# A change to a kernel

A Trainium2 kernel in Tile. Each change is traced through the code before it is run; then its result is given, and at the end why.

## The inputs

From the reference program:

~~~python
D_MODEL = 1024
BATCH = 1
SEQ = 256
DEPTH = 1
N_BRANCH = 4
BRANCH_WIDTH = 512
RWKV_HEADS = 8
RWKV_HEAD_DIM = BRANCH_WIDTH // RWKV_HEADS
RWKV_DECAY_RANK = 64
RWKV_ICL_RANK = 64
RWKV_VALUE_RANK = 32
RWKV_GATE_RANK = 128
RWKV_LNX_EPS = 64e-5
HGRN_HEADS = 4
HGRN_HEAD_DIM = BRANCH_WIDTH // HGRN_HEADS
MLSTM_HEADS = 4
MLSTM_HEAD_DIM = BRANCH_WIDTH // MLSTM_HEADS
CHUNK = 64
LRU_BLOCKS = 8
LRU_BLOCK_DIM = BRANCH_WIDTH // LRU_BLOCKS
LRU_C = 8.0
CONV_WIDTH = 4
N_EXPERTS = 32
TOP_K = 4
D_EXPERT = 1024
SWIGLU_LIMIT = 7.0
SWIGLU_ALPHA = 1.702
EXPERT_BLOCK = 128
D_PLE = 256
LN_EPS = 1e-5
NORM_EPS = 1e-6
DEEPNORM_ALPHA = (2 * DEPTH) ** 0.25
DEEPNORM_BETA = (8 * DEPTH) ** -0.25
RWKV_SPLITS = (BRANCH_WIDTH, BRANCH_WIDTH, BRANCH_WIDTH, RWKV_DECAY_RANK, RWKV_ICL_RANK, RWKV_GATE_RANK)
RWKV_COLS = 3 * BRANCH_WIDTH + RWKV_DECAY_RANK + RWKV_ICL_RANK + RWKV_GATE_RANK
HGRN_COLS = 4 * BRANCH_WIDTH
MLSTM_COLS = 4 * BRANCH_WIDTH + 2 * MLSTM_HEADS
~~~

The reference program's inputs, by name, type and shape:

~~~text
x: float32 [1, 256, 1024]
p: float32 [1, 1, 256, 256]
w_in_first: float32 [1024, 11016]
w_in_rest: float32 [0, 1024, 11048]
rwkv_mu: float32 [1, 1792]
rwkv_w0: float32 [1, 512]
rwkv_w2: float32 [1, 64, 512]
rwkv_a0: float32 [1, 512]
rwkv_a2: float32 [1, 64, 512]
rwkv_v0: float32 [0, 512]
rwkv_v2: float32 [0, 32, 512]
rwkv_g2: float32 [1, 128, 512]
rwkv_k_k: float32 [1, 512]
rwkv_k_a: float32 [1, 512]
rwkv_r_k: float32 [1, 8, 64]
rwkv_lnx_g: float32 [1, 512]
rwkv_lnx_b: float32 [1, 512]
hgrn_lower_bounds: float32 [1, 512]
hgrn_norm_w: float32 [1, 512]
mlstm_conv_w: float32 [1, 4, 1024]
mlstm_conv_b: float32 [1, 1024]
mlstm_i_bias: float32 [1, 4]
mlstm_f_bias: float32 [1, 4]
mlstm_norm_w: float32 [1, 512]
lru_conv_w: float32 [1, 4, 512]
lru_conv_b: float32 [1, 512]
lru_wx: float32 [1, 8, 64, 64]
lru_bx: float32 [1, 8, 64]
lru_wa: float32 [1, 8, 64, 64]
lru_ba: float32 [1, 8, 64]
lru_lambda: float32 [1, 512]
w_branch: float32 [1, 4, 512, 1024]
w_out: float32 [1, 1024, 1024]
ln1_g: float32 [1, 1024]
ln1_b: float32 [1, 1024]
router_w: float32 [1, 1024, 32]
router_b: float32 [1, 32]
expert_w_gu: float32 [1, 32, 1024, 2048]
expert_b_gu: float32 [1, 32, 2048]
expert_w_down: float32 [1, 32, 1024, 1024]
expert_b_down: float32 [1, 32, 1024]
ple_gate_w: float32 [1, 1024, 1024]
ple_proj_w: float32 [1, 256, 1024]
ln2_g: float32 [1, 1024]
ln2_b: float32 [1, 1024]
~~~

## The kernel

This version passes the check below. Parts that the changes do not touch are left out, as marked.

~~~python
import math
from contextlib import ExitStack
import numpy as np
import concourse.bass as bass
import concourse.tile as tile
from concourse import mybir
from concourse._compat import with_exitstack
F32 = mybir.dt.float32
F32R = mybir.dt.float32r
I32 = mybir.dt.int32
U32 = mybir.dt.uint32
AF = mybir.ActivationFunctionType
ALU = mybir.AluOpType
AX = mybir.AxisListType
PSUM = bass.MemoryType.PSUM
D = 1024
T = 256
W = 512
NE = 32
KT = D // 128
ALPHA = 2.0 ** 0.25
KAPPA = math.exp(-0.5)
CAP = 64
# ... lines 24 to 29 left out
    def cols(name, o, n=512):
        return [(name + str(i), [(o + 256 * i, 256)], (0, KT)) for i in range(n // 256)]
    def rows(name, o):
        return [(name + str(i), [(o, 512)], (4 * i, 4 * i + 4)) for i in range(2)]
# ... lines 34 to 41 left out
BLOCKS = _blocks()
BLK = {}
# ... lines 44 to 47 left out
WTOT = _o
PCN = [("mu", 14), ("w0", 4), ("a0", 4), ("kk", 4), ("ka", 4), ("rk", 4), ("hlb", 4), ("mcw", 32), ("mcb", 8),
       ("lcw", 16), ("lcb", 4), ("lbx", 4), ("lba", 4), ("lam", 4), ("ib", 1), ("fb", 1), ("l1g", 8), ("l1b", 8), ("rb", 1), ("hnw", 4), ("mnw", 4),
       ("lnxg", 4), ("lnxb", 4)]
PC = {}
# ... lines 53 to 56 left out
NPC = _o
RW = {}
# ... lines 59 to 62 left out
NRW = _o
CN = {}
# ... lines 65 to 69 left out
NCN = _o
KEPT = CN["bones"][0]
LEVELS = (0, 1, 2, 4, 8, 16, 32)
def _constants():
    c = np.zeros((128, NCN), np.float32)
    p = np.arange(128)
    def put(name, v):
        o, n = CN[name]
        c[:, o:o + n] = np.asarray(v, np.float32).reshape(128, n)
# ... lines 79 to 95 left out
    s, t = p[:, None] % 64, np.arange(64)[None, :]
    for i, b in enumerate(LEVELS):
        lv[:, i] = (s // b % 2 == 0) & (t // b == s // b + 1) if b else s == t
    return c, lv.reshape(128, -1)
AGE = 13
class Arena:
    G, B = 32, 2048 // 32
    def __init__(self, t, cols):
        self.t, self.n = t, cols // self.G
        self.used = np.zeros(self.n, bool)
        self.freed = np.zeros(self.n, np.int64)
        self.now, self.live, self.peak, self.tight, self.low = 1, {}, 0, False, False
    def get(self, shape, dt=F32):
        n = int(np.prod(shape[1:]))
        g = -(-n // self.G)
        if g > self.n:
            return None
        w = np.lib.stride_tricks.sliding_window_view(np.where(self.used, 1 << 60, self.freed), g).max(axis=1)
        if not self.tight:
            edge = np.flatnonzero(np.diff(np.concatenate([[True], self.used, [True]]).astype(int)))
            for a, b in edge.reshape(-1, 2):
                w[a:max(a, b - g + 1)] = [(b - a - g if v < self.now - AGE else v + (1 << 30)) for v in w[a:max(a, b - g + 1)]]
        if self.tight:
            B = self.B
            if g >= B:
                w = np.where(np.arange(len(w)) % B, 1 << 60, w)
            else:
                whole = np.repeat(~self.used[:self.n // B * B].reshape(-1, B).any(axis=1), B)
                whole = np.append(whole, np.zeros(self.n - len(whole), bool))
                w = w + np.where(np.lib.stride_tricks.sliding_window_view(whole, g).any(axis=1), 1 << 40, 0)
        if self.low:
            w = np.where(w < 1 << 60, w >> 40 << 40, w) + np.arange(len(w))
        o = int(np.argmin(w))
        if w[o] >= 1 << 60:
            return None
        self.used[o:o + g] = True
        self.peak = max(self.peak, int(self.used.sum()))
        ap = self.t[:shape[0], o * self.G:o * self.G + n]
        if dt != F32:
            ap = ap.bitcast(dt)
        if len(shape) > 2:
            d = " ".join("abcdef"[:len(shape) - 1])
            ap = ap.rearrange("p (%s) -> p %s" % (d, d), **dict(zip("abcdef", shape[1:])))
        self.live[id(ap)] = (o, g, shape, ap)
        return ap
    def blocks(self):
        return int((~self.used[:self.n // self.B * self.B].reshape(-1, self.B).any(axis=1)).sum())
    def free(self, *aps):
        for ap in aps:
            o, g, _, _ = self.live.pop(id(ap))
            self.used[o:o + g] = False
            self.freed[o:o + g] = self.now
            self.now += 1
class Slots:
    def __init__(self, pool, n):
        self.pool, self.idle, self.live = pool, list(range(n)), {}
    def get(self, dt):
        assert self.idle, "no slot"
        i = self.idle.pop(0)
        t = self.pool.tile([128, 2048], dt, name="slot%d" % i, tag="slot%d" % i)
        self.live[id(t)] = i, t
        return t
    def free(self, t):
        self.idle.append(self.live.pop(id(t))[0])
NSLOT = 14
LAG = 1
BY_POOL = ("v2", "hf0", "lx1", "lx3", "lg0", "lg1", "lg2", "lg3", "g1_0", "g1_2")
KEEP = (2, 2, 1)
PLE = (4, 5)
TOGETHER = 3
COLS = 52736 - NSLOT * 2048 - 1024 - 320 - 256
@with_exitstack
def hybrid_kernel(ctx: ExitStack, tc: tile.TileContext, xT, x, w_in, pc_d, rows_d, cn_d, lv_d, wa2, g2, lrub, w_br,
                  w_out, rw_d, w_gu, b_gu, w_dn, b_dn, pT, w_pg, w_pp, out, dbg=None):
    nc = tc.nc
    V, G, S, PE, SY = nc.vector, nc.gpsimd, nc.scalar, nc.tensor, nc.sync
    pool = ctx.enter_context(tc.tile_pool(name="sb", bufs=1))
    ar = Arena(pool.tile([128, COLS], F32, name="arena"), COLS)
    sl = Slots(ctx.enter_context(tc.tile_pool(name="sl", bufs=1)), NSLOT)
    more = []
    late, clock = [], [0]
    def al(shape, dt=F32):
        while True:
            for a in [ar] + [a for a, _ in more]:
                ap = a.get(shape, dt)
                if ap is not None:
                    return ap
            if not late:
                break
            release(late.pop(0)[1])
        t = sl.get(F32)
        more.append((Arena(t, 2048), t))
        return more[-1][0].get(shape, dt)
    def release(ap):
        if id(ap) in ar.live:
            ar.free(ap)
            return
        a, t = next(m for m in more if id(ap) in m[0].live)
        a.free(ap)
        if not a.live:
            more.remove((a, t))
            sl.free(t)
    def fr(*aps):
        for ap in aps:
            release(ap)
    def fr_later(*aps):
        late.extend((clock[0] + LAG, ap) for ap in aps)
    def tick():
        clock[0] += 1
        while late and late[0][0] <= clock[0]:
            release(late.pop(0)[1])
    ohp = ctx.enter_context(tc.tile_pool(name="ohp", bufs=2))
    dram = ctx.enter_context(tc.tile_pool(name="dram", bufs=1, space=bass.MemoryType.DRAM))
    psp = ctx.enter_context(tc.tile_pool(name="ps", bufs=1, space=PSUM))
    ctx.enter_context(tc.manual_schedule())
    banks, bank_of = list(range(8)), {}
    def bank():
        assert banks, "no bank"
        i = banks.pop(0)
        t = psp.tile([128, 512], F32, name="bank%d" % i, tag="bank%d" % i)
        bank_of[id(t)] = i, t
        return t
    def done_with(*ts):
        for t in ts:
            banks.append(bank_of.pop(id(t))[0])
    def flat(a):
        n = len(a.shape) - 1
        return a if n == 1 else a.rearrange({2: "p a b -> p (a b)", 3: "p a b c -> p (a b c)",
                                             4: "p a b c d -> p (a b c d)"}[n])
    def fetch(src, shape, dt=F32):
        t = al(shape, dt)
        SY.dma_start(flat(t) if len(src.shape) == 2 else t, src)
        return t
    def in_slot(t, shape):
        n = int(np.prod(shape[1:]))
        a = t[:, 0:n]
        return a if len(shape) == 2 else a.rearrange("p (a b) -> p a b", a=shape[1])
    xin = al([128, KT, T])
    xh_t, xl_t = sl.get(F32R), sl.get(F32R)
    xh, xl = in_slot(xh_t, [128, KT, T]), in_slot(xl_t, [128, KT, T])
    stream, place, ready = [], {}, {}
    st = {"next": 0, "out": 0, "ahead": 4, "slots": 1, "keep": 3}
    LATE = "br2_3"
    tails = [("dn", e, 512, 1) for e in (NE - 2, NE - 1)]
    def want(key, src, shape):
        stream.append((key, src, shape))
    def pump():
        while st["next"] < len(stream):
            key, src, shape = stream[st["next"]]
            if st["out"] >= st["ahead"]:
                break
            if key in tails:
                if len(sl.idle) < len(tails):
                    break
                for key, _, shape in stream[st["next"]:]:
                    t = sl.get(F32)
                    place[key] = (sl.free, t)
                    ready[key] = in_slot(t, shape)
                for cc, k, n in ((0, 0, 4), (256, 0, 2), (256, 2, 2)):
                    for key, src, _ in stream[st["next"]:]:
                        src = src.rearrange("p (k c) -> p k c", k=4)
                        SY.dma_start(ready[key][:, k:k + n, cc:cc + 256], src[:, k:k + n, cc:cc + 256])
                st["next"] = len(stream)
                break
            spare = ar.blocks() if ar.tight else 0
            if st["slots"] == 0 and spare + len(sl.idle) <= st["keep"]:
                break
            if len(sl.idle) > st["slots"]:
                t = sl.get(F32)
                place[key] = (sl.free, t)
# ... lines 266 to 289 left out
    def drop(key):
        f, t = place.pop(key)
        f(t)
        del ready[key]
        st["out"] -= 1
    def split(src, lo_eng=None):
        n = int(np.prod(src.shape[1:]))
        t = sl.get(F32R)
        hi, lo = t[:, 0:n], t[:, n:2 * n]
        if len(src.shape) == 3:
            hi, lo = (a.rearrange("p (a b) -> p a b", a=src.shape[1]) for a in (hi, lo))
        S.copy(hi, src)
        (lo_eng or V).tensor_sub(lo, src, hi)
        return t, hi, lo
    def mm3(o, a, b, first, last):
        PE.matmul(o, a[0], b[0], start=first, stop=False)
        PE.matmul(o, a[0], b[1], start=False, stop=False)
        PE.matmul(o, a[1], b[0], start=False, stop=last)
    units, posted = [], set()
    def unit(key, pre, mm, post, name=None, need=None):
        units.append((key, pre, mm, post, name, need))
    def want_block(n):
        o, c, k = BLK[n]
        want(n, w_in[:, o:o + k * c], [128, k, c])
# ... lines 314 to 335 left out
        def mm():
            t, hi, lo = v["w"]
            z = v["z"] = mate["z"] if half else bank()
            if mate is not None:
                mate["z"] = z
            o = z[:m, T * (half or 0):T * (half or 0) + T]
            for k in range(KT):
                mm3(o, (hi[:, k], lo[:, k]), (xh[:, k], xl[:, k]), k == 0, k == KT - 1)
            sl.free(t)
        def post():
            if half == 0:
                return
            z = v["z"]
            use(z if half else z[:m, :T])
            done_with(z)
        unit(key, pre, mm, post, name)
    def z_units(name, n, use):
        for c in range(n):
            key = name + str(c // 2)
            if c % 2 == 0:
                want_block(key)
            z_unit(key, (c % 2) * 128, 128, c % 2 == 1, lambda z, c=c: use(c, z), name + str(c))
# ... lines 358 to 363 left out
                def pre(k0=k0, key=key):
                    v["w", key, k0] = split(ready[key][:, k0:k0 + 2])
                    if k0:
                        drop(key)
                def mm(i=i, k0=k0, key=key):
                    t_, hi, lo = v.pop(("w", key, k0))
                    if i == 0 and k0 == 0:
                        v["z"] = [bank(), bank()]
                    for k in range(2):
                        kk = 4 * i + k0 + k
                        for t in range(2):
                            tt = slice(t * 128, t * 128 + 128)
                            mm3(v["z"][t], (xh[:, kk, tt], xl[:, kk, tt]), (hi[:, k], lo[:, k]), kk == 0, kk == KT - 1)
                    sl.free(t_)
                def post(i=i, k0=k0):
                    if i and k0:
                        for t in range(2):
                            use(t, v["z"][t])
                        done_with(*v["z"])
                unit(key, pre, mm, post, name if i and k0 else None)
    lz = {}
    def C(name):
        o, n = CN[name]
        return lz["cn"][:, o:o + n] if o < KEPT else lz["cn2"][:, o - KEPT:o - KEPT + n]
    def pcs(name, n):
        return lz["pc"][:, PC[name]:PC[name] + n]
    def P(name, i):
        return lz["pc"][:, PC[name] + i:PC[name] + i + 1]
    def col3(a, w):
        return a.rearrange("p (c o) -> p c o", o=1).to_broadcast([128, a.shape[1], w])
    def PB(name, n=4, w=256):
        return col3(pcs(name, n), w)
    def b4():
        return al([128, 4, 256])
    def hb(a, w=128):
        return col3(a, w)
    def hv(a, w=128):
        return a.rearrange("p (h v) -> p h v", v=w)
    def until(*names):
        while any(n not in posted for n in names):
            yield
    yhl = {}
    def new_y(n):
        t = sl.get(F32R)
        return t, in_slot(t, [128, 4, T]), t[:, 1024:2048].rearrange("p (c t) -> p c t", c=4)
# ... lines 409 to 427 left out
    def dump(name, ys):
        if dbg is not None and name in dbg:
            for t in range(2):
                SY.dma_start(dbg[name][t * 128:t * 128 + 128], ys[t])
    def rsqrt(a):
        G.tensor_tensor(a, a, lz["half"].to_broadcast(list(a.shape)), op=ALU.pow)
# ... lines 434 to 445 left out
        V.tensor_reduce(va, hv(y2, width), axis=AX.X, op=ALU.add)
# ... lines 447 to 452 left out
    Z = {}
    def dest(name):
        if name not in Z:
            Z[name] = b4()
        return Z[name]
    def shifted(z, i, o):
        m = P("mu", i)
        S.activation(o, z, AF.Copy, scale=Z["omu"][:, i:i + 1])
        V.scalar_tensor_tensor(o[:, 1:], z[:, :T - 1], m, o[:, 1:], op0=ALU.mult, op1=ALU.add)
    def use_xw(c, z):
        if c == 0:
            Z["omu"] = al([128, 14])
            V.tensor_scalar(Z["omu"], pcs("mu", 14), -1.0, 1.0, op0=ALU.mult, op1=ALU.add)
        Z["xw" + str(c)] = al([128, T])
        shifted(z, 12 + c, Z["xw" + str(c)])
# ... lines 468 to 471 left out
    def rwkv():
# ... lines 473 to 503 left out
        S.activation(eL, Lp, AF.Exp, scale=-KAPPA)
        yield
        S.activation(emL, Lp, AF.Exp, scale=KAPPA)
        S.activation(eLx, Lx, AF.Exp, scale=-KAPPA)
# ... lines 508 to 529 left out
        BK = in_slot(BK_t, [128, 4, 512]).rearrange("p c (n i s) -> p c n i s", n=4, i=2)
        AR_t = sl.get(F32)
        AR = in_slot(AR_t, [128, 4, 512]).rearrange("p c (n i s) -> p c n i s", n=4, i=2)
        def ch(t):
            return t.rearrange("p c (n s) -> p (c n) s", s=64)
        def pick(t, i):
            return t.rearrange("p c n i s -> p (c n) i s")[:, :, i, :]
# ... lines 537 to 556 left out
        MA, MR = [[al([128, 2, 4, 64]) for c in range(4)] for i in range(2)]
        rmask = C("rmask").rearrange("p (o s) -> p o s", o=1).to_broadcast([128, 4, 128])
        hn = [m.rearrange("p h n s -> p (h n) s") for m in MA]
        nbd = dram.tile([2, 32, 32, 32], F32, name="nbd")
# ... lines 561 to 563 left out
        def nb_out(c):
            for d in range(2):
                SY.dma_start(nbd[d, 8 * c:8 * c + 8].rearrange("b s t -> s b t"),
                             hn[c][32 * d:32 * d + 32, :, 32 * d:32 * d + 32])
# ... lines 568 to 584 left out
        NB = al([128, 32, 32])
# ... lines 586 to 603 left out
        VS = []
# ... lines 605 to 630 left out
        XT = al([128, 16, 32])
        G.tensor_copy(XT, X.rearrange("p i k -> p k i"))
        fr_later(NB, X, prd)
        for _ in tm:
# ... lines 635 to 637 left out
        YT = al([64, 32, 64])
        XQ = al([64, 32, 32])
        X11, Q = XQ[0:32], XQ[32:64]
        G.memset(YT[32:64, :, 0:32], 0.0)
        xtd = dram.tile([2, 32, 16, 2, 32], F32, name="xtd")
# ... lines 643 to 649 left out
        def heads(a, j):
            return a.rearrange("p (c j v) -> p c j v", c=4, j=2)[:, :, j]
        def pairs(p, j):
            return p[64 * j:64 * j + 64, 0:256].rearrange("p (c v) -> p c v", c=4)
        def akv_of(n):
            p = bank()
            for h in range(8):
                PE.matmul(pairs(p, h % 2)[:, h // 2], MA[h // 2][64:128, h % 2, n], VS[n][64:128, h * 64:h * 64 + 64],
                          start=True, stop=True)
            for j in range(2):
                S.copy(heads(VS[n][0:64], j), pairs(p, j))
            done_with(p)
# ... lines 662 to 688 left out
        def finish(t, y, r0):
            V.tensor_add(y, y, r0)
            fr(r0)
            yield from head_norm(y, 64e-5, 64, True)
            yA.append(y)
# ... lines 694 to 770 left out
        for _ in fin:
# ... lines 772 to 780 left out
    def use_tok(name, func):
        def use(t, z):
            if t == 0:
                Z[name] = al([128, 2, 512])
            S.activation(Z[name][:, t], z, func)
        return use
    z_tok("hi", use_tok("hi", AF.Copy))
    z_tok("hg", use_tok("hg", AF.Copy))
    def hgrn():
# ... lines 790 to 802 left out
        S.activation(ta, ta, AF.Exp, scale=-1.0)
        S.activation(tb, zf, AF.Exp, scale=-1.0)
        yield
        G.tensor_scalar_min(tb, tb, 1e18)
        S.activation(ta, ta, AF.Ln, bias=1.0)
        V.scalar_tensor_tensor(hP, zf, 0.0, ta, op0=ALU.min, op1=ALU.subtract)
# ... lines 809 to 812 left out
        S.activation(hk, zf, AF.Sigmoid, scale=-1.0)
# ... lines 814 to 826 left out
        def prods(b, k, q):
            p = bank()
            for t in range(2):
                for h in range(4):
                    o = slice((t * 4 + h) * 64, (t * 4 + h) * 64 + 64)
                    for g in range(2):
                        gg = slice(t * 128 + g * 64, t * 128 + g * 64 + 64)
                        PE.matmul(p[64 * g:64 * g + 64, o], k[:, h, gg], q[:, h, gg], start=True, stop=True)
            i = LEVELS.index(b)
            V.copy_predicated(near, lz["lv"][:, i:i + 1, :].to_broadcast([128, 8, 64]), hv(p, 64))
            done_with(p)
# ... lines 838 to 841 left out
            def two(a, i):
                return a.rearrange("p h (n two b) -> p (h n) two b", two=2, b=b)[:, :, i, :]
# ... lines 844 to 905 left out
        yield from to_channels(1, yB, "hnw")
    def conv(z, acc, w, nt, c, bias):
        S.activation(acc, z, AF.Identity, scale=P(w, 3 * nt + c), bias=P(bias, c))
        for j in range(3):
            d = 3 - j
            V.scalar_tensor_tensor(acc[:, d:], z[:, :T - d], P(w, j * nt + c), acc[:, d:], op0=ALU.mult, op1=ALU.add)
    def use_mif(z):
        i4 = Z["mif"] = al([36, T])
        S.activation(i4[0:4], z[0:4], AF.Identity, bias=lz["pc"][0:4, PC["ib"]:PC["ib"] + 1])
        S.activation(i4[32:36], z[32:36], AF.Identity, bias=lz["pc"][32:36, PC["fb"]:PC["fb"] + 1])
# ... lines 916 to 919 left out
    def use_mv(t, z):
        if t == 0:
            Z["mv"] = al([128, 2, 4, 129])
            G.memset(Z["mv"][:, :, :, 128:129], 1.0)
        S.copy(Z["mv"][:, t, :, 0:128], hv(z))
    z_tok("mv", use_mv)
    z_tok("mo", use_tok("mo", AF.Sigmoid))
    def mlstm():
# ... lines 928 to 983 left out
        SC = 128.0 ** -0.5
# ... lines 985 to 997 left out
        V.scalar_tensor_tensor(W1, hv(p), SC, W1, op0=ALU.mult, op1=ALU.mult)
# ... lines 999 to 1038 left out
        S.activation(lt[0], lt[0], AF.Exp, scale=-1.0)
# ... lines 1040 to 1088 left out
        S.activation(u1, u1, AF.Sqrt, scale=2.0)
# ... lines 1090 to 1111 left out
    ORD = (1, 2, 3, 0)
    sgs, M = {}, {}
    def gate_units(n, cs=range(8)):
        mate = {}
        for c in cs:
            key = "g%d%d" % (n, c // 2)
            if c % 2 == 0:
                want_block(key)
            def use(z, c=c):
                sg = sgs[n, c // 2] = al([128, 2, T])
                S.activation(sg, z.rearrange("p (a t) -> p a t", a=2), AF.Sigmoid)
            z_unit(key, (c % 2) * 128, 128, c % 2 == 1, use, "g%d_%d" % (n, c), half=c % 2, mate=mate)
# ... lines 1124 to 1130 left out
            def pre(d2=d2, key=key, v=v):
                v["w"] = split(ready[key][:, d2 % 2])
                if d2 % 2:
                    drop(key)
            def mm(d2=d2, v=v):
                t, hi, lo = v["w"]
                _, yh, yl = yhl[n]
                p = v["p"] = bank()
                for j in range(2):
                    for c in range(4):
                        o = slice((j * 4 + c) * 128, (j * 4 + c) * 128 + 128)
                        mm3(p[:, j * T:j * T + T], (hi[:, o], lo[:, o]), (yh[:, c], yl[:, c]), c == 0, c == 3)
                sl.free(t)
# ... lines 1144 to 1169 left out
    PARTS = [(0, 0, 512), (0, 512, 512), (1, 0, 512), (1, 512, 256), (1, 768, 256)]
    def out_units():
        v = {}
        def pre(d):
            v[d] = split(ready["wo%d" % (d // 2)][:, d % 2])
            if d % 2:
                drop("wo%d" % (d // 2))
        def mm(ds, parts, last):
            for t, o, n in parts:
                tt = slice(t * 128, t * 128 + 128)
                for d in ds:
                    _, hi, lo = v[d]
                    mh, ml = in_slot(M["h"], [128, 8, T])[:, d], in_slot(M["l"], [128, 8, T])[:, d]
                    if d == 0:
                        acc[t, o] = bank()
                    mm3(acc[t, o][:, 0:n], (mh[:, tt], ml[:, tt]), (hi[:, o:o + n], lo[:, o:o + n]), d == 0, d == 7)
            if last:
                for d in ds:
                    sl.free(v.pop(d)[0])
        def nothing():
            pass
# ... lines 1191 to 1207 left out
    def want_up(i):
        for half in ((0, 0), (1, 0), (0, 1), (1, 1)):
            c0 = half[0] * D + half[1] * 512
            for k in range(2):
                for e in (2 * i, 2 * i + 1):
                    want(("gu", e, c0, k), w_gu[e, c0 // 512, k], [128, 4, 512])
    def want_down(i):
        for j in range(2):
            for k in range(2):
                for e in (2 * i, 2 * i + 1):
                    want(("dn", e, j * 512, k), w_dn[e, j, k], [128, 4, 512])
        if i in PLE:
            j = PLE.index(i)
            for k in range(2):
                want(("pg", 0, j * 512, k), w_pg[j, k], [128, 4, 512])
            want(("pp", 0, j * 512, 0), w_pp[j], [128, 2, 512])
# ... lines 1224 to 1227 left out
    want_down(NE // 2 - 1)
    st["ahead"] = 2
    pump()
    lz["pc"] = fetch(pc_d, [128, NPC])
    lz["half"] = al([128, 1])
    G.memset(lz["half"], -0.5)
    lz["wa2"] = fetch(wa2, [128, W])
    st["ahead"] = 3
    pump()
    lz["cn"] = fetch(cn_d[:, 0:KEPT], [128, KEPT])
# ... lines 1238 to 1241 left out
    def step():
        for g in list(chains):
            if next(g, "end") == "end":
                chains.remove(g)
    L = len(units)
    for u in range(-2, L + 1):
        tick()
        pump()
        if u + 2 < L:
            units[u + 2][1]()
        if 0 <= u < L:
            need = units[u][5]
            while need is not None and not need():
                step()
            units[u][2]()
        if u >= 1:
            units[u - 1][3]()
            if units[u - 1][4]:
                posted.add(units[u - 1][4])
            if units[u - 1][4] == LATE:
                ar.tight = ar.low = True
                st["ahead"], st["slots"] = 1 << 30, 4
                lz["x1"] = [fetch(x[t * 128:t * 128 + 128], [128, D]) for t in range(2)]
                lz["rsup"] = ohp.tile([128, 256], F32R, name="rsup", bufs=1)
                S.copy(lz["rsup"][:, 0:128], C("sup"))
                S.copy(lz["rsup"][:, 128:256], C("ones"))
                lz["rw"] = fetch(rw_d, [128, KT, NE])
                ar.low = False
            if units[u - 1][4] == "br0_3":
                lz["bias_t"], lz["bias"] = sl.get(F32R), []
                for i, a in enumerate(lz["raw"]):
                    b = lz["bias_t"][0:a.shape[0], i * D:i * D + D]
                    S.copy(b, a)
                    for q in range(NE, a.shape[0], 2 * NE):
                        G.tensor_sub(b[q:q + NE], a[q:q + NE], b[q:q + NE])
                    lz["bias"].append(b)
                fr_later(*lz.pop("raw"))
            if units[u - 1][4] == "g0_7":
                sl.free(xh_t)
                sl.free(xl_t)
                fr(lz["cn2"], Z["omu"])
                ar.low = True
                lz["raw"] = [al([128, D]), al([2 * NE, D])]
                for j, src in enumerate((b_gu[:, 0:D], b_gu[:, D:2 * D], b_dn)):
                    for i in range(2):
                        q = (2 * (j % 2) + i) * NE
                        SY.dma_start(lz["raw"][j // 2][q:q + NE], src)
                lz["pT"] = fetch(pT, [128, 2, T])
                ar.low = False
                st["ahead"], st["slots"] = 1 << 30, 4
        if u >= 0:
            step()
        if u + 2 == L:
            st["slots"] = 2
    assert not chains
    sl.free(M["h"])
    sl.free(M["l"])
    x1, ms = lz["x1"], [al([128, 3]) for t in range(2)]
    s6 = [al([128, 4, 6]) for t in range(2)]
    pump()
    tp = [bank() for k2 in range(3)]
    def summed(t, o, n):
        V.scalar_tensor_tensor(x1[t][:, o:o + n], x1[t][:, o:o + n], ALPHA, acc[t, o][:, 0:n], op0=ALU.mult, op1=ALU.add)
        for i in range(o // 256, (o + n) // 256):
            V.bn_stats(s6[t][:, i], x1[t][:, i * 256:i * 256 + 256])
        done_with(acc[t, o])
    def normed(t):
        m = ms[t]
        V.bn_aggr(m[:, 0:2], s6[t])
        V.tensor_scalar_add(m[:, 2:3], m[:, 1:2], 1e-5)
        rsqrt(m[:, 2:3])
        for j in range(2):
            a = x1[t][:, j * 512:j * 512 + 512]
            V.tensor_scalar(a, a, m[:, 0:1], m[:, 2:3], op0=ALU.subtract, op1=ALU.mult)
    def turned(t):
        for k2 in range(4):
            for j in range(2):
                o = (2 * k2 + j) * 128
                PE.transpose(tp[k2][:, j * T + t * 128:j * T + t * 128 + 128], x1[t][:, o:o + 128], C("ident"))
    summed(*PARTS[0])
    summed(*PARTS[1])
    normed(0)
    summed(*PARTS[2])
    summed(*PARTS[3])
    tp.append(bank())
    turned(0)
    summed(*PARTS[4])
    normed(1)
    turned(1)
    x1s = [split(a, G) for a in x1]
    fr(*ms, *s6)
    def gained(o, p, k2):
        for j in range(2):
            k = 2 * k2 + j
            if j:
                S.activation(o[:, k], p[:, j * T:j * T + T], AF.Identity, scale=P("l1g", k), bias=P("l1b", k))
            else:
                V.tensor_scalar(o[:, k], p[:, j * T:j * T + T], P("l1g", k), P("l1b", k), op0=ALU.mult, op1=ALU.add)
    moe = x1
    def residual(t):
        for j in range(2):
            p = bank()
            for k in range(4):
                PE.transpose(p[:, k * 128:k * 128 + 128], xT1[:, 4 * j + k, t * 128:t * 128 + 128], C("ident"))
            S.activation(moe[t][:, j * 512:j * 512 + 512], p, AF.Copy, scale=ALPHA)
            done_with(p)
    xT1, lgT = al([128, KT, T]), al([128, T])
    pl = bank()
    for k2 in range(4):
        gained(xT1, tp[k2], k2)
        done_with(tp[k2])
    for k in range(KT):
        o = k % 4 * NE
        PE.matmul(pl[o:o + NE, 0:T], lz["rw"][:, k], xT1[:, k], start=k < 4, stop=k >= 4, tile_position=(0, o))
    S.activation(lgT, pl[:, 0:T], AF.Identity, bias=P("rb", 0))
    done_with(pl)
    residual(0)
    pl = bank()
    for t in range(2):
        PE.matmul(pl[:, t * NE:t * NE + NE], lgT[:, t * 128:t * 128 + 128], C("sel3"), start=True, stop=True)
    residual(1)
    st["slots"] = 0
    ses, narrow, wide = {}, {}, {}
    def select(i):
        ses[i] = ohp.tile([128, 2 * CAP], F32R, name="se")
        G.tensor_copy(ses[i].rearrange("p (e s) -> p e s", e=2), col3(C("sel3")[:, 2 * i:2 * i + 2], CAP))
    bias, early = lz["bias"], []
    def add_bias(p, se, j, o):
        bs, n = slice(2 * NE * (j % 2), 2 * NE * (j % 2) + 2 * NE), p.shape[1]
        PE.matmul(p, se[bs], bias[j // 2][bs, o:o + n], start=True, stop=False)
    def biased(p, se, c0, j):
        if p in early:
            early.remove(p)
            return
        add_bias(p, se, j, c0 % D)
    iota = C("iota")
    def over(a, n):
        return a.rearrange("p t (o j) -> p t o j", o=1).to_broadcast([128, 2, n, a.shape[2]])
    pg0 = [bank(), bank()]
    m8, i8, f8 = al([128, 2, 8]), al([128, 2, 8], U32), al([128, 2, 8])
    e4, sm = al([128, 2, 4]), al([128, 2, 1])
    oh4, gw, rk = al([128, 2, NE, 4]), al([128, 2, NE]), al([128, 2, NE])
    mk = ohp.tile([128, 2, NE], F32R, name="mk", bufs=1)
    for t in range(2):
        lt = pl[:, t * NE:t * NE + NE]
        V.max(m8[:, t], lt)
        V.max_index(i8[:, t], m8[:, t], lt)
    done_with(pl)
    select(0)
    biased(pg0[0], ses[0], 0, 0)
    V.tensor_copy(f8, i8)
    V.tensor_tensor(oh4, iota[:, 0:NE].rearrange("p (t e o) -> p t e o", t=1, o=1).to_broadcast([128, 2, NE, 4]),
                    over(f8[:, :, 0:4], NE), op=ALU.is_equal)
    with nc.allow_low_precision(reason="every sum is 0 or 1"):
        V.tensor_reduce(mk, oh4, axis=AX.X, op=ALU.add)
# ... lines 1397 to 1407 left out
    def weigh():
        V.tensor_reduce(sm, e4, axis=AX.X, op=ALU.add)
        V.reciprocal(sm, sm)
        V.tensor_mul(e4, e4, sm.to_broadcast([128, 2, 4]))
        V.tensor_mul(oh4, oh4, over(e4, NE))
        V.tensor_reduce(gw, oh4, axis=AX.X, op=ALU.add)
        fr(m8, i8, f8, e4, sm, oh4)
    def gather(q):
        oh = ohp.tile([128, 2, 4, CAP], F32R, name="oh")
        io = iota[:, 1:1 + CAP].rearrange("p (o s) -> p o s", o=1).to_broadcast([128, 4, CAP])
        for t in range(2):
            V.tensor_tensor(oh[:, t], io, col3(rk[:, t, 4 * q:4 * q + 4], CAP), op=ALU.is_equal)
        if q == 0:
            biased(pg0[1], ses[0], D, 1)
            early.extend(pg0)
        xg = al([128, KT, 4 * CAP])
        for k2 in range(KT // 2):
            p = bank()
            for j in range(2):
                k = 2 * k2 + j
                for t in range(2):
                    for i in range(2):
                        PE.matmul(p[:, j * 256:j * 256 + 256], x1s[t][1 + i][:, k * 128:k * 128 + 128], flat(oh[:, t]),
                                  start=t == 0 and i == 0, stop=t == 1 and i == 1)
            gained(xg, p, k2)
            done_with(p)
            if k2 == 1:
                xg_of[q] = xg, None
                yield
                if q == 0:
                    weigh()
                pg, pgT = al([128, 2, 4, CAP]), al([128, 2, 2, 128])
                xg_of[q] = xg, pgT
                for t in range(2):
                    V.tensor_mul(pg[:, t], oh[:, t], col3(gw[:, t, 4 * q:4 * q + 4], CAP))
        p = bank()
        for e2 in range(2):
            for t in range(2):
                PE.transpose(p[:, (e2 * 2 + t) * 128:(e2 * 2 + t) * 128 + 128], flat(pg[:, t, 2 * e2:2 * e2 + 2]),
                             C("ident"))
        S.copy(pgT, p.rearrange("p (a b c) -> p a b c", a=2, b=2))
        done_with(p)
        fr(pg)
        yield
    def chunk(*key):
        pump()
        return ready[key]
    def swiglu(g_, u_, s_, pg):
        V.tensor_scalar_min(g_, pg[0], 7.0)
        S.activation(s_, g_, AF.Sigmoid, scale=1.702)
        V.tensor_scalar(u_, pg[1], -7.0, 7.0, op0=ALU.max, op1=ALU.min)
        V.tensor_mul(g_, g_, s_)
        V.scalar_tensor_tensor(u_, u_, 1.0, g_, op0=ALU.add, op1=ALU.mult)
    def prod(p, se, ex, lhs, kind, c0, b0, ks):
        if ks[0] == 0:
            biased(p, se, c0, b0)
        for k in ks:
            for a in range(2):
                PE.matmul(p[64 * a:64 * a + 64], lhs(a, k), chunk(kind, ex[a], c0, k // 4)[:, k % 4], start=False,
                          stop=k == KT - 1)
            if k % 4 == 3:
                for a in range(2):
                    drop((kind, ex[a], c0, k // 4))
                    pump()
    def combine(pgT, half, y, o):
        n = y.shape[1]
        for t in range(2):
            p = bank()
            PE.matmul(p[:, 0:n], pgT[:, half, t], y, start=True, stop=True)
            V.tensor_add(moe[t][:, o:o + n], moe[t][:, o:o + n], p[:, 0:n])
            done_with(p)
        fr(y)
        if half and o + n == D:
            fr(pgT)
    def stats2(o, n):
        for i in range(o // 256, (o + n) // 256):
            for t in range(2):
                V.bn_stats(s2[t][:, i], moe[t][:, i * 256:i * 256 + 256])
    def ending(ex, lhs, se, pgT):
        ps, ys = [bank(), bank()], []
        part = [slice(h * 256, h * 256 + 256) for h in range(2)]
        def down(h, k, s):
            for a in range(2):
                PE.matmul(ps[h][64 * a:64 * a + 64, 0:256], lhs(a, k), ready["dn", ex[a], 512, s][:, k % 4, part[h]],
                          start=False, stop=k == KT - 1)
        for h in range(2):
            add_bias(ps[h][:, 0:256], se, 2, 512 + h * 256)
            for k in LO:
                down(h, k, 0)
        combine(*rest.pop())
        stats2(0, 512)
        for h in range(2):
            for k in HI:
                down(h, k, 1)
                if h and k == 5:
                    combine(pgT, 1, ys[0], 512)
                    stats2(512, 256)
            ys.append(al([128, 256]))
            S.copy(ys[h], ps[h][:, 0:256])
        combine(pgT, 1, ys[1], 768)
        stats2(768, 256)
        done_with(*ps)
    LO, HI, ALL = range(0, 4), range(4, 8), range(0, 8)
    rest = []
    act, hTs = {}, {}
    def turn(i, j):
        if j == 0:
            hTs[i] = al([128, KT, 2 * CAP])
        u = act.pop((i, j))
        p = bank()
        for f in range(4):
            PE.transpose(p[:, f * 128:f * 128 + 128], u[:, f * 128:f * 128 + 128], C("ident"))
        S.copy(hTs[i][:, 4 * j:4 * j + 4], p.rearrange("p (f s) -> p f s", f=4))
        done_with(p)
        fr(u)
    def up(i):
        ex = (2 * i, 2 * i + 1)
        xg = xg_of[i // 2][0]
        xs = [xg[:, :, (e % 4) * CAP:(e % 4) * CAP + CAP] for e in ex]
        if i + 1 < NE // 2:
            select(i + 1)
        se = ses[i]
        def lx(a, k):
            return xs[a][:, k]
        for j in range(2):
            pg = [bank(), bank()] if i or j else pg0
            prod(pg[0], se, ex, lx, "gu", j * 512, 0, LO)
            if i == 0 and j == 0:
                next(first)
            if i and j == 0:
                turn(i - 1, 0)
                turn(i - 1, 1)
            prod(pg[0], se, ex, lx, "gu", j * 512, 0, HI)
            if j == 0:
                for a in rest:
                    combine(*a)
                del rest[:]
            if i == 0:
                st["keep"] = KEEP[j]
            prod(pg[1], se, ex, lx, "gu", D + j * 512, 1, ALL)
            g_, u_, s_ = al([128, 512]), al([128, 512]), al([128, 512])
            swiglu(g_, u_, s_, pg)
            done_with(*pg)
            fr(g_, s_)
            act[i, j] = u_
        if i == 0:
            st["keep"] = 5
    def down(i, filler):
        ex, se = (2 * i, 2 * i + 1), ses.pop(i)
        hT = hTs.pop(i)
        def lh(a, k):
            return hT[:, k, a * CAP:a * CAP + CAP]
        last = i == NE // 2 - 1
        p = bank()
        prod(p, se, ex, lh, "dn", 0, 2, LO)
        filler()
        prod(p, se, ex, lh, "dn", 0, 2, HI)
        for j in range(2):
            if j:
                if last:
                    ending(ex, lh, se, xg_of[i // 2][1])
                    break
                p = bank()
                prod(p, se, ex, lh, "dn", 512, 2, LO)
                prod(p, se, ex, lh, "dn", 512, 2, HI)
            y = al([128, 512])
            S.copy(y, p)
            done_with(p)
            rest.append((xg_of[i // 2][1], i % 2, y, j * 512))
        fr(hT)
    def ple(j):
        cc = slice(j * 512, j * 512 + 512)
        pp = [bank(), bank()]
        for k in range(KT):
            for t in range(2):
                PE.matmul(pp[t], xT1[:, k, t * 128:t * 128 + 128], chunk("pg", 0, j * 512, k // 4)[:, k % 4],
                          start=k == 0, stop=k == KT - 1)
            if k % 4 == 3:
                drop(("pg", 0, j * 512, k // 4))
                pump()
        for t in range(2):
            sg = al([128, 512])
            S.activation(sg, pp[t], AF.Sigmoid)
            p = bank()
            for k in range(2):
                PE.matmul(p, lz["pT"][:, k, t * 128:t * 128 + 128], chunk("pp", 0, j * 512, 0)[:, k], start=k == 0,
                          stop=k == 1)
            V.tensor_mul(sg, sg, p)
            V.tensor_add(moe[t][:, cc], moe[t][:, cc], sg)
            fr(sg)
            done_with(p)
        done_with(*pp)
        drop(("pp", 0, j * 512, 0))
        pump()
    OB = 96
    ob = []
    def some():
        ob.append(ob.pop(0))
        return ob[-1]
    def overflow(e, ec, blk_no):
        s0 = 1 + CAP + blk_no * OB
        em = al([128, NE])
        V.tensor_scalar(em, iota[:, 0:NE], ec, None, op0=ALU.is_equal)
        se = ov["se"]
        tmp = al([128, NE])
        col = al([128, 4])
        V.tensor_mul(tmp, C("sel3"), em)
        V.tensor_reduce(col[:, 0:1], tmp, axis=AX.X, op=ALU.add)
        V.tensor_copy(se[:, 0:OB], col[:, 0:1].to_broadcast([128, OB]))
        oh = ov["oh"]
        pg = al([128, 2, 4 * CAP])
        for t in range(2):
            V.tensor_mul(tmp, rk[:, t], em)
# ... lines 1621 to 1624 left out
            V.tensor_scalar_mul(pg[:, t, 0:OB], oh[:, t, 0:OB], col[:, 1:2])
        xg = al([128, KT, 4 * CAP])
        for k in range(KT):
            p = some()
            for t in range(2):
                for i in range(2):
                    PE.matmul(p[:, 0:OB], x1s[t][1 + i][:, k * 128:k * 128 + 128], oh[:, t, 0:OB],
                              start=t == 0 and i == 0, stop=t == 1 and i == 1)
            S.activation(xg[:, k, 0:OB], p[:, 0:OB], AF.Identity, scale=P("l1g", k), bias=P("l1b", k))
        pgT = al([128, 2, 2, 128])
        p = some()
        for t in range(2):
            PE.transpose(p[0:OB, t * 128:t * 128 + 128], pg[:, t, 0:OB], C("ident"))
        S.copy(pgT[0:OB, 0], p[0:OB, 0:256].rearrange("p (b c) -> p b c", b=2))
        hT = al([128, KT, 2 * CAP])
        def dyn(w, c):
            ts = [al([128, 4, 512]) for i in range(2)]
            for i in range(2):
                SY.dma_start(flat(ts[i]), w[bass.ds(e, 1), c, i].rearrange("o p c -> p (o c)"))
            return ts
        for j in range(2):
            pq = []
            for half in range(2):
                p = some()
                add_bias(p[0:OB], se[:, 0:OB], half, j * 512)
                w = dyn(w_gu, 2 * half + j)
                for k in range(KT):
                    PE.matmul(p[0:OB], xg[:, k, 0:OB], w[k // 4][:, k % 4], start=False, stop=k == KT - 1)
                fr(*w)
                pq.append(p[0:OB])
            ga_, up_ = al([128, 512]), al([128, 512])
            sg_ = al([128, 512])
            swiglu(ga_[0:OB], up_[0:OB], sg_[0:OB], pq)
            p = some()
            for f in range(4):
                PE.transpose(p[:, f * 128:f * 128 + OB], up_[0:OB, f * 128:f * 128 + 128], C("ident")[0:OB, 0:OB])
            S.copy(hT[:, 4 * j:4 * j + 4, 0:OB], p.rearrange("p (f s) -> p f s", f=4)[:, :, 0:OB])
            fr(ga_, up_, sg_)
        y = al([128, D])
        for j in range(2):
            cc = slice(j * 512, j * 512 + 512)
            p = some()
            add_bias(p[0:OB], se[:, 0:OB], 2, j * 512)
            w = dyn(w_dn, j)
            for k in range(KT):
                PE.matmul(p[0:OB], hT[:, k, 0:OB], w[k // 4][:, k % 4], start=False, stop=k == KT - 1)
            fr(*w)
            S.copy(y[0:OB, cc], p[0:OB])
            for t in range(2):
                p = some()
                PE.matmul(p, pgT[0:OB, 0, t], y[0:OB, cc], start=True, stop=True)
                V.tensor_add(moe[t][:, cc], moe[t][:, cc], p)
        fr(em, tmp, col, pg, xg, pgT, hT, y)
    ov = {}
    def overflows():
        ov["se"] = ohp.tile([128, 2 * CAP], F32R, name="se")
        ov["oh"] = ohp.tile([128, 2, 4 * CAP], F32R, name="oh")
        ob.extend(bank() for i in range(6))
        ec = al([128, 1])
        with tc.If(lz["most"] > CAP):
            G.memset(ec, 0.0)
            with tc.For_i(0, NE) as e:
                for blk_no in range(2):
                    overflow(e, ec, blk_no)
                V.tensor_scalar_add(ec, ec, 1.0)
        fr(ec)
        done_with(*ob)
    first = gather(0)
    next(first)
    st["keep"] = 0
    pump()
    st["keep"] = KEEP[2]
    fr(lz["rw"], lgT)
    s2, m2 = [al([128, 4, 6]) for t in range(2)], [al([128, 4]) for t in range(2)]
    def filler(i):
        if i == NE // 2 - 1:
            for a in rest:
                combine(*a)
            del rest[:]
        if i == NE // 2 - 2:
            turn(i + 1, 0)
            turn(i + 1, 1)
        if i == NE // 2 - 3:
            for name in ("ln2g", "ln2b"):
                wide[name] = al([128, D])
                for j in range(2):
                    cc = slice(j * 512, j * 512 + 512)
                    p = bank()
                    PE.matmul(p, narrow["one"], narrow[name][:, cc], start=True, stop=True)
                    S.copy(wide[name][:, cc], p)
                    done_with(p)
            fr(*narrow.values())
        if i % 2 == 0:
            q = i // 2
            fr(xg_of[q][0])
            if q + 1 < NE // 4:
                for _ in gather(q + 1):
                    pass
    up(0)
    for i in range(NE // 2):
        if i == 0:
            p = bank()
            for t in range(2):
                PE.matmul(p[0:1, 0:NE], lz["rsup"][:, 128:129], mk[:, t], start=t == 0, stop=t == 1)
            cmx, cmi = al([1, 1]), al([1, 1], I32)
            V.tensor_reduce(cmx, p[0:1, 0:NE], axis=AX.X, op=ALU.max)
            V.tensor_copy(cmi, cmx)
            done_with(p)
        if i == 1:
            lz["most"] = nc.values_load(cmi[0:1, 0:1], min_val=0, max_val=T)
            fr(cmx, cmi)
        if i == NE // 2 - 4:
            for name in ("ln2g", "ln2b"):
                o, n = RW[name]
                narrow[name] = al([1, n])
                SY.dma_start(narrow[name], rows_d[:, o:o + n])
            narrow["one"] = al([1, 128])
            G.memset(narrow["one"], 1.0)
        if i + 1 < NE // 2:
            up(i + 1)
        else:
            overflows()
        down(i, lambda: filler(i))
        if i in PLE:
            ple(PLE.index(i))
        if i == PLE[1]:
            fr(xT1, lz["pT"])
    for t in range(2):
        m = m2[t]
        V.bn_aggr(m[:, 0:2], s2[t])
        V.tensor_scalar_add(m[:, 2:3], m[:, 1:2], 1e-5)
        rsqrt(m[:, 2:3])
    m = m2[0]
    V.scalar_tensor_tensor(m[:, 3:4], m[:, 0:1], -1.0, m[:, 2:3], op0=ALU.mult, op1=ALU.mult)
    for t, j in ((0, 1), (0, 0), (1, 0), (1, 1)):
        m, cc = m2[t], slice(j * 512, j * 512 + 512)
        o = moe[t][:, cc]
        if (t, j) == (0, 1):
            S.activation(o, o, AF.Identity, scale=m[:, 2:3], bias=m[:, 3:4])
            G.tensor_mul(o, o, wide["ln2g"][:, cc])
            G.tensor_add(o, o, wide["ln2b"][:, cc])
        else:
            V.scalar_tensor_tensor(o, o, m[:, 0:1], wide["ln2g"][:, cc], op0=ALU.subtract, op1=ALU.mult)
            V.scalar_tensor_tensor(o, o, m[:, 2:3], wide["ln2b"][:, cc], op0=ALU.mult, op1=ALU.add)
        (S if (t, j) == (0, 1) else SY).dma_start(out[t * 128:t * 128 + 128, cc], o)
def _layout(i):
# ... lines 1771 to 1773 left out
    for _, segs, (k0, k1) in BLOCKS:
        cols = [w[k0:k1, :, o:o + n] if o is not None else np.zeros((k1 - k0, 128, n), w.dtype) for o, n in segs]
        blk = np.concatenate(cols, axis=2)
        parts.append(blk.transpose(1, 0, 2).reshape(128, -1))
    w_in = np.concatenate(parts, axis=1)
    def ch(a):
        return a.reshape(-1, 128).T
    def col4(a, q=0):
        o = np.zeros((128, 1), a.dtype)
        o[q:q + 4, 0] = a.reshape(-1)
        return o
    def col(a):
        return np.concatenate([a.reshape(-1, 1), np.zeros((128 - a.size, 1), a.dtype)])
# ... lines 1787 to 1793 left out
    bd = np.zeros((128, 2, 4, 128), i["lru_wx"].dtype)
    for a, n in enumerate(("lru_wx", "lru_wa")):
        for g in range(8):
            o = 64 * (g % 2)
# ... lines 1798 to 1800 left out
    def chunks(a):
        e, r, c = a.shape
        return f(a.reshape(e, r // 512, 4, 128, c // 512, 512).transpose(0, 4, 1, 3, 2, 5)).reshape(
            e, c // 512, r // 512, 128, 2048)
# ... lines 1805 to 1813 left out
_INS = ["xT", "x", "w_in", "pc_d", "rows_d", "cn_d", "lv_d", "wa2", "g2", "lrub", "w_br", "w_out", "rw_d", "w_gu",
        "b_gu", "w_dn", "b_dn", "pT", "w_pg", "w_pp"]
def kernel(**inputs):
# ... lines 1817 to 1821 left out
    for name in _INS:
        a = np.ascontiguousarray(laid[name])
        arrays["in_" + name] = a
        args.append(nc.dram_tensor("in_" + name, a.shape, mybir.dt.from_np(a.dtype), kind="ExternalInput").ap())
    out = nc.dram_tensor("out_0", (T, D), F32, kind="ExternalOutput").ap()
    with tile.TileContext(nc) as tc:
        hybrid_kernel(tc, *args, out)
    r = run_bass_kernel_spmd(nc, [arrays], core_ids=[0])
    return np.asarray(r.results[0]["out_0"]).reshape(1, T, D)
~~~

## The check

Each version is built for the chip and then run in the instruction-level simulator with its race detector on. The run must end, and the outputs must be finite and agree with the reference within bounds. A version can fail by a data race, a semaphore race, a deadlock, NaN or inf, wrong values, a read of memory that it has not written, or a refusal by the build. The simulator fills memory that was never written with NaN and refuses most reads of bytes that still belong to an earlier tile. Tile gives a tile its slot at its first write; tiles of one tag take their slots in the order in which the code first writes them, while other ready work may be reordered; a deadlock over slots is found when the kernel is built.

## Change 1, to the kernel above

~~~diff
--- before.py
+++ after.py
@@ -163,7 +163,7 @@
 KEEP = (2, 2, 1)
 PLE = (4, 5)
 TOGETHER = 3
-COLS = 52736 - NSLOT * 2048 - 1024 - 320 - 256
+COLS = 52736 - NSLOT * 2048 - 1024 - 320 - 512
 @with_exitstack
 def hybrid_kernel(ctx: ExitStack, tc: tile.TileContext, xT, x, w_in, pc_d, rows_d, cn_d, lv_d, wa2, g2, lrub, w_br,
                   w_out, rw_d, w_gu, b_gu, w_dn, b_dn, pT, w_pg, w_pp, out, dbg=None):
@@ -1267,15 +1267,6 @@
                 S.copy(lz["rsup"][:, 128:256], C("ones"))
                 lz["rw"] = fetch(rw_d, [128, KT, NE])
                 ar.low = False
-            if units[u - 1][4] == "br0_3":
-                lz["bias_t"], lz["bias"] = sl.get(F32R), []
-                for i, a in enumerate(lz["raw"]):
-                    b = lz["bias_t"][0:a.shape[0], i * D:i * D + D]
-                    S.copy(b, a)
-                    for q in range(NE, a.shape[0], 2 * NE):
-                        G.tensor_sub(b[q:q + NE], a[q:q + NE], b[q:q + NE])
-                    lz["bias"].append(b)
-                fr_later(*lz.pop("raw"))
             if units[u - 1][4] == "g0_7":
                 sl.free(xh_t)
                 sl.free(xl_t)
@@ -1291,6 +1282,15 @@
                 st["ahead"], st["slots"] = 1 << 30, 4
         if u >= 0:
             step()
+        if u + 6 == L:
+            lz["bias_t"], lz["bias"] = sl.get(F32R), []
+            for i, a in enumerate(lz["raw"]):
+                b = lz["bias_t"][0:a.shape[0], i * D:i * D + D]
+                S.copy(b, a)
+                for q in range(NE, a.shape[0], 2 * NE):
+                    V.tensor_sub(b[q:q + NE], a[q:q + NE], b[q:q + NE])
+                lz["bias"].append(b)
+            fr(*lz.pop("raw"))
         if u + 2 == L:
             st["slots"] = 2
     assert not chains
@@ -1328,7 +1328,11 @@
     summed(*PARTS[4])
     normed(1)
     turned(1)
-    x1s = [split(a, G) for a in x1]
+    x1s = []
+    for a in x1:
+        t = sl.get(F32R)
+        x1s.append((t, t[:, 0:D], t[:, D:2 * D]))
+        S.copy(x1s[-1][1], a)
     fr(*ms, *s6)
     def gained(o, p, k2):
         for j in range(2):
@@ -1350,6 +1354,8 @@
     for k2 in range(4):
         gained(xT1, tp[k2], k2)
         done_with(tp[k2])
+    for a, (_, hi, lo) in zip(x1, x1s):
+        V.tensor_sub(lo, a, hi)
     for k in range(KT):
         o = k % 4 * NE
         PE.matmul(pl[o:o + NE, 0:T], lz["rw"][:, k], xT1[:, k], start=k < 4, stop=k >= 4, tile_position=(0, o))
@@ -1363,7 +1369,7 @@
     st["slots"] = 0
     ses, narrow, wide = {}, {}, {}
     def select(i):
-        ses[i] = ohp.tile([128, 2 * CAP], F32R, name="se")
+        ses[i] = ohp.tile([128, 2 * CAP], F32R, name="se", bufs=4)
         G.tensor_copy(ses[i].rearrange("p (e s) -> p e s", e=2), col3(C("sel3")[:, 2 * i:2 * i + 2], CAP))
     bias, early = lz["bias"], []
     def add_bias(p, se, j, o):
@@ -1569,6 +1575,8 @@
                     break
                 p = bank()
                 prod(p, se, ex, lh, "dn", 512, 2, LO)
+                if i == NE // 2 - 2:
+                    combine(*rest.pop())
                 prod(p, se, ex, lh, "dn", 512, 2, HI)
             y = al([128, 512])
             S.copy(y, p)
@@ -1677,7 +1685,7 @@
         fr(em, tmp, col, pg, xg, pgT, hT, y)
     ov = {}
     def overflows():
-        ov["se"] = ohp.tile([128, 2 * CAP], F32R, name="se")
+        ov["se"] = ohp.tile([128, 2 * CAP], F32R, name="se", bufs=4)
         ov["oh"] = ohp.tile([128, 2, 4 * CAP], F32R, name="oh")
         ob.extend(bank() for i in range(6))
         ec = al([128, 1])
@@ -1742,8 +1750,11 @@
             G.memset(narrow["one"], 1.0)
         if i + 1 < NE // 2:
             up(i + 1)
-        else:
+        if i == NE // 2 - 5:
+            st["keep"] = 9
+        if i == NE // 2 - 3:
             overflows()
+            st["keep"] = 5
         down(i, lambda: filler(i))
         if i in PLE:
             ple(PLE.index(i))
~~~

### Trace

1. Hunks, in order.
- `COLS` loses 256 more columns.
- The bias block leaves the `br0_3` branch and reappears at `u + 6 == L`. It now uses `V.tensor_sub` instead of G, and `fr` instead of `fr_later`.
- `x1s` is built by hand: slot and hi copy at once, the lo subtraction after the `gained` loop.
- Tag `se` gets `bufs=4` in both places.
- `down(14)` gets an extra `combine(*rest.pop())`.
- `overflows()` moves from i = 15 to i = 13, with `keep` 9 set at i = 11 and 5 after it.

2. Space. A `se` tile is 128 F32R columns, 512 bytes per partition. Going from 2 to 4 buffers adds 2 × 512 = 1024 bytes. `COLS` falls by 256 × 4 = 1024 bytes. The sum is unchanged, to the byte. `COLS` is now 52736 − 28672 − 1024 − 320 − 512 = 22208, which is 694 groups of 32. Whole 2048-column blocks: 694 // 64 = 10, and before 702 // 64 = 10. The block count that `pump` sees does not drop.

3. Is `lz["raw"]` present at `u + 6 == L`? It is created when `g0_7` is posted, and that needs the index of `g0_7` to be at most L − 7. `ORD = (1, 2, 3, 0)` puts branch 0 last, and `br0_3` and the out units follow its gates. The number of out units and the interleaving (lines 1144 to 1169 and 1191 to 1207) are left out. Six units after `g0_7` suffice. A miss would be a KeyError at build; nothing printed shows one.

4. Bias operands. `raw[0]` has 128 rows, so q = 32 and 96; `raw[1]` has 64 rows, so q = 32. In `V.tensor_sub(b[q:q + NE], a[q:q + NE], b[q:q + NE])` both SBUF inputs and the output start in the same quadrant, so the Vector-engine hang over inputs starting in different quadrants, which the Trainium skill's VectorE page describes, does not arise. The ScalarE copy to `b` and the vector read of it are ordered by Tile's tracking. Immediate `fr` only returns bytes of the one arena tile to the Python allocator; a later writer overlapping them gets a tracked dependency. `bias = lz["bias"]` is read after the loop, so the name exists.

5. Is there a slot for `bias_t` there? After `g0_7`, `st["slots"]` is 4, so weight streaming into slots leaves four idle, and it falls to 2 only at `u + 2 == L`, later than L − 6. Splits and `M` also take slots, in partly unseen lines. No shortage can be demonstrated.

6. `x1s`. Each tuple is `(t, t[:, 0:D], t[:, D:2 * D])`, the same layout that `split` gives for n = 1024. Lo is written by `V.tensor_sub(lo, a, hi)`. Could `a` have changed by then? `moe = x1` is only an alias, and its first overwrite is `residual(0)`, emitted after the router matmuls and so after the subtraction. The first reader of lo is the gather matmul `x1s[t][1 + i]`; `first = gather(0)` is started much later. Written before read, with the old x1. Both inputs start at partition 0.

7. Slots of `se`. `select(0)` is early; `up(i)` selects i + 1. After `up(14)` the code has made se 0 to 15. Then `ov["se"]` is the 17th tile and takes the slot of se 12. `ses.pop(12)` happened in `down(12)`, whose bias matmuls are all emitted before. Still needed afterwards: 13, 14, 15. Three live plus one is four. With two buffers this would have been a cycle; `bufs=4` closes it. `up(15)` selects nothing, so no later `se` is asked for.

8. Slots of `oh`, two buffers. `filler(12)` runs `gather(7)`, the last one, inside `down(12)`. So at i = 13 all eight gathers are emitted, and `ov["oh"]` is the ninth tile and the last. It waits only on `oh` 6, already fully emitted.

9. Banks. At i = 13 after `up(14)`, each `pg` pair has been returned by `done_with(*pg)`, `turn` returns its own, and `combine` too. `p` in `down(12)` is returned. So eight are free, six go to `ob`, and `done_with(*ob)` returns them before `down(13)`. The wide-row bank in `filler(13)` comes after that.

10. Data that `overflow` needs at i = 13: `rk` and `gw`, never freed in printed lines; `x1s`, never freed; `C("sel3")`; `lz["most"]`, loaded at i = 1. Lines 1621 to 1624 are left out but their names are not altered. Does moving the additions break a sum? `moe[t]` is only added to, both there and in later `combine` calls. `stats2` runs only in `ending`, at i = 15, for each range of columns after every addition to it.

11. Arena during overflow. Live at its worst: `xg` 2048, `hT` 2048, two `dyn` tiles 4096, `pg` 512, `pgT` 512, then either three 512 tiles or `y` 1024, plus small ones. That is about four whole blocks and one or two more. `keep = 9` makes `pump` stop while nine whole blocks or idle slots remain. It is set before `down(11)`. Then come `down(11)`, `up(13)`, `down(12)` and `up(14)`, consuming 8 + 16 + 8 + 16 chunks, enough drops for the reserve to be reached. Later `al` calls (`hT` 13, two `act` tiles, `narrow`) may shave a block or two. The need still fits.

12. Does `keep = 9` starve the stream, so `ready[key]` misses? Slots: 14 less two `x1s` and one `bias_t` is 11. Arena users there: x1 2048, one xg 2048, pgT 1024, hT 2048, acts and temporaries near 2500, narrow near 2200, y 1024, constants and the like near 1000. That is near seven blocks, leaving about three or four, so about 14 places less 9 is about 5 chunks. A `prod` step needs two at once, `ex[0]` and `ex[1]` of one k half, and each drop is followed by `pump()`. The exact total rests on unseen constant sizes and lines 266 to 289. Margin exists.

13. The extra `combine` in `down(14)`. Rest after `up(15)` is empty, since j = 0 there combines and clears it. `down(14)` at j = 0 appends `(pgT, 0, y, 0)`; in j = 1 after LO it is popped. half is 0, so `pgT` is not freed and only `y` is. Then j = 1 appends the second, which `filler(15)` combines. At `ending`, `rest.pop()` gets only `down(15)`'s j = 0 entry. `p` is held while `combine` takes one bank at a time. The pending group in `p` sits in another bank, so a `start` in the combine bank clears no bits of it; the PSUM page of the Trainium skill limits that clearing to the bank written.

14. `tails` need `len(sl.idle) >= 2`; after overflow `keep` is 5 again as before, with overflow's buffers freed by `fr(em, ...)`. At i = 15 neither `up` nor `overflows` runs, so pressure is lower than before the change.

15. Weighing. The riskiest new access is `ov["se"]` while se 13, 14 and 15 are still to be read; `bufs=4` at both calls closes it. Next is the deferred lo, closed by its place before `residual(0)`. What remains is allocator exhaustion at build, in partly unseen lines. The forecast is a pass.

Verdict before the run: it passes the check (chance of passing: 77 in 100).

### Result

The version passed the check. It also gave the right result on a Trainium2 chip.

## Why change 1 passed

A near version deadlocked:

~~~text
DeadlockException: Deadlock detected!
Tile se_7504 (needed by I-7505, InstTensorCopy from kernel.py::1373) is waiting for a slot of tag 'se' (without tag= or offset=, a tile's tag is its name) of pool 'ohp' (bufs=2); all of that tag's slots are held by se_7069, se_7257.
If the tiles on a line above must be live at the same time, raise bufs= for their tag or give some of them another tag.
  line 1838, in kernel: with tile.TileContext(nc) as tc:
~~~

From that version to this one:

~~~diff
--- before.py
+++ after.py
@@ -164,5 +164,5 @@
 PLE = (4, 5)
 TOGETHER = 3
-COLS = 52736 - NSLOT * 2048 - 1024 - 320 - 256
+COLS = 52736 - NSLOT * 2048 - 1024 - 320 - 512
 @with_exitstack
 def hybrid_kernel(ctx: ExitStack, tc: tile.TileContext, xT, x, w_in, pc_d, rows_d, cn_d, lv_d, wa2, g2, lrub, w_br,
@@ -1370,5 +1370,5 @@
     ses, narrow, wide = {}, {}, {}
     def select(i):
-        ses[i] = ohp.tile([128, 2 * CAP], F32R, name="se")
+        ses[i] = ohp.tile([128, 2 * CAP], F32R, name="se", bufs=4)
         G.tensor_copy(ses[i].rearrange("p (e s) -> p e s", e=2), col3(C("sel3")[:, 2 * i:2 * i + 2], CAP))
     bias, early = lz["bias"], []
@@ -1686,5 +1686,5 @@
     ov = {}
     def overflows():
-        ov["se"] = ohp.tile([128, 2 * CAP], F32R, name="se")
+        ov["se"] = ohp.tile([128, 2 * CAP], F32R, name="se", bufs=4)
         ov["oh"] = ohp.tile([128, 2, 4 * CAP], F32R, name="oh")
         ob.extend(bank() for i in range(6))
~~~

The easiest place to break is the tag `se` once `overflows()` runs at i = 13, before `down(13)`. By then `up(14)` has called `select(15)`, and se 13, 14 and 15 are unread by their `down` calls; `ov["se"]` is a fourth live tile. With `bufs=4`, se 15 takes se 11's slot and `ov["se"]` takes se 12's. Both are finished by `down(11)` and `down(12)`, emitted earlier.

The near version differs only in `COLS` and the two `bufs=4`. Its message says `se_7504`, wanted by the `G.tensor_copy` in `select`, has no slot, as `se_7069` and `se_7257` hold both. Likely these are se 15 and se 13, 14. A slot comes back only after `down(13)`, whose matmuls follow the `tc.If` block in program order; the block likely cannot be passed while Pool waits on se 15, which closes the cycle.

The unchanged kernel also has se i, i+1 and i+2 asked for under two buffers, but `overflows()` stood at i = 15, after the last `select` and `down(14)`, so the copy only waited for a `down` that no block held back. The rule, that a tag's live tiles must fit its slots, comes from the message.

The trace in hindsight. Step 7 decided it: four live `se` tiles, and two buffers a cycle. The near run's message names `select`'s copy, one tile before the `ov["se"]` that step 7 discusses. Step 11 is false in "`hT` 2048": `al([128, KT, 2 * CAP])` is 8 × 128 = 1024 columns. Step 12 repeats "hT 2048" for the one `hT` alive there, again 1024. Step 11 also sets the three 512 tiles beside two `dyn` tiles, but `fr(*w)` has returned those before `ga_`, `up_` and `sg_` are allocated. These errors overstate the need. Steps 3, 5 and 12 rested on left-out lines (unit order, slot use, `pump`, constants); the run settles their doubts about `lz["raw"]`, the slot for `bias_t` and the arena. The chip run gave the right result too.

To carry over. When a runtime-conditional block is moved ahead of the last reader of a rotating tag, count every tile of that tag live at the block, including ones selected ahead, against `bufs`.
